# A change to a kernel

A Trainium2 kernel in raw Bass. Each change is traced through the code before it is run; then its result is given, and at the end why.

## The inputs

From the reference program:

~~~python
D_MODEL = 1024
BATCH = 1
SEQ = 512
DEPTH = 2
PLE_DIM = 256
ROPE_THETA = 500000.0
MAX_POS_OFFSET = 4096
A_HEAD_DIM = 64
A_HEADS = D_MODEL // (2 * A_HEAD_DIM)
A_ROT = A_HEAD_DIM // 4
A_PATTERNS = ((128, 1), (512, 4), (2048, 16))
B_HEADS = D_MODEL // 128
B_Q_LORA = 3 * D_MODEL // 8
B_KV_LORA = D_MODEL // 4
B_NOPE = 64
B_ROPE = 32
B_V = 64
C_HEAD_DIM = 64
C_HEADS = D_MODEL // (2 * C_HEAD_DIM)
C_ROT = C_HEAD_DIM // 4
D_FF = 256 * math.ceil(8 * D_MODEL / 3 / 256)
CONV_WIDTH = 3
Q_BLOCK = 128
LN_EPS = 1e-5
RMS_EPS = 1e-6
NEG_INF = -1e30
N_AB = (DEPTH + 1) // 2
N_C = DEPTH // 2
ALPHA = (2 * DEPTH) ** 0.25
BETA = (8 * DEPTH) ** -0.25
A_WIDTH = A_HEADS * A_HEAD_DIM
AB_IN = 3 * A_WIDTH + B_Q_LORA + B_KV_LORA + B_ROPE
AB_MIX = A_WIDTH + B_HEADS * B_V
C_QK = C_HEADS * 2 * C_HEAD_DIM
C_MIX = C_HEADS * 2 * C_HEAD_DIM
N_BRANCH = 4
BRANCH_WIDTH = D_MODEL // N_BRANCH
HEAD_DIM = 64
NSA_HEADS = BRANCH_WIDTH // HEAD_DIM
NSA_CMP_LEN = 32
def setup_inputs(seed=0):
    out = dict(first_inputs(seed))
    for name, value in second_inputs(seed + 1).items():
        if name != "x":
            out[name + "_2"] = value
    return out
def setup_inputs(seed=0):
    import zlib
    import numpy as np
    out = dict(_drawn_inputs(seed))
    spreads = {}
    factors = {'ab_q_norm': 8.0,
     'ab_kv_norm': 8.0,
     'c_subln': 8.0,
     'ffn_conv_b': 7.645,
     'cmp_pos_2': 5.358,
     'cmp_b1_2': 21.996,
     'cmp_b2_2': 8.0}
    for name, (base, spread) in spreads.items():
        noise = np.random.default_rng([zlib.crc32(name.encode()), seed]).standard_normal(out[name].shape)
        drawn = base * np.exp(spread * noise) if base else spread * noise
        out[name] = __import__('jax').numpy.asarray(drawn.astype(out[name].dtype))
    for name, factor in factors.items():
        out[name] = (out[name] * factor).astype(out[name].dtype)
    return out
~~~

## The kernel

This version passes the check below. Parts that the changes do not touch are left out, as marked.

~~~python
import math
from contextlib import ExitStack
import numpy as np
import concourse.bass as bass
from concourse import mybir
F32 = mybir.dt.float32
F32R = mybir.dt.float32r
BF16 = mybir.dt.bfloat16
I32 = mybir.dt.int32
ALU = mybir.AluOpType
ACT = mybir.ActivationFunctionType
AX_X = mybir.AxisListType.X
P = 128
S = 512
D = 1024
KD = D // P
ST = S // P
DEPTH = 2
HD = 64
A_HEADS = 8
B_HEADS, B_NOPE, B_ROPE, B_QK = 8, 64, 32, 96
# ... lines 22 to 33 left out
RING = 2
# ... lines 35 to 39 left out
        for key in keys:
            self.add(key)
    def add(self, key):
        assert key not in self.value, key
# ... lines 44 to 70 left out
BLOCKS = block_plan()
AT = {key: n for n, key in enumerate(BLOCKS)}
# ... lines 73 to 83 left out
TABS = {}
# ... lines 85 to 91 left out
NTABS = _at
# ... lines 93 to 97 left out
def weight_stream(a):
# ... lines 99 to 104 left out
    for n, key in enumerate(BLOCKS):
        kind, at = key[0], key[1:]
# ... lines 107 to 125 left out
        elif kind == "vC":
            half, i = divmod(at[0], 4)
# ... lines 128 to 132 left out
        elif kind in ("gate", "up"):
            put(n, _tile(a["ffn_w_" + kind][at[0]][:, P * at[1]:P * at[1] + P]))
        elif kind == "down":
            layer, half, i = at
# ... lines 137 to 205 left out
        for lo in range(0, P, width):
# ... lines 207 to 217 left out
def table_pack():
# ... lines 219 to 232 left out
    for lo in range(0, P, B_ROPE):
# ... lines 234 to 242 left out
    half = HD // 8
    inv = np.float32(ROPE_THETA) ** (-np.arange(half, dtype=np.float32) / np.float32(half))
    full = np.zeros(P, np.float32)
    for lo in (0, HD):
# ... lines 247 to 287 left out
def attention_units():
    units = [("A", j) for j in range(A_HEADS // 2)] + [("B", j) for j in range(B_HEADS // 2)]
# ... lines 290 to 296 left out
UNITS = attention_units()
# ... lines 298 to 307 left out
ROPES = rope_jobs()
ROPES_1 = len(ROPES) - 5 * DEPTH
ROPE_AT = {key: n for n, key in enumerate(ROPES)}
# ... lines 311 to 320 left out
PLE_BANK, GATE_BANK = (4, 6, 0, 1), (5, 7, 2, 3)
# ... lines 322 to 324 left out
def build(nc, dram, out):
    ctx = ExitStack()
    with ctx:
        def sb(name, shape, dt=F32):
# ... lines 329 to 344 left out
        work = sb("work", [P, 6, S])
# ... lines 346 to 362 left out
        banks = ctx.enter_context(nc.psum_tensor("bank", [P, 8, S], F32))
        psum = [banks[:, i, :] for i in range(8)]
# ... lines 365 to 375 left out
        def parts(name, kb, *shape, base=region_at):
            size = 4 * int(np.prod(shape))
            return [nc.alloc_sbuf_tensor_at(f"{name}_{part}", [P, *shape], F32R, offset=base + int(1024 * kb) + i * size)
                    for i, part in enumerate(("hi", "lo"))]
# ... lines 380 to 384 left out
        LATE_KB = REGION - (NTABS - TABS["cos2"]) / KB
        late = place(LATE_KB, NTABS - TABS["cos2"])
# ... lines 387 to 391 left out
        perm_a, perm_b = tab("perm_a", P), tab("perm_b", P)
        inv_count = tab("inv_count", 2 * S).rearrange("p (t s) -> p t s", t=2)
        moving = parts("moving", 0, KD, S)
        moving_c = parts("moving_c", 32, KD, S)
# ... lines 396 to 406 left out
        qk_a = place(64, 8, S)
# ... lines 408 to 412 left out
        cos_a, sin_a = rope_a[:, 0, :], rope_a[:, 1, :]
        cos_b, sin_b = place(116, S), place(118, S)
        qk_c = place(64, 16, S)
        v_c = place(96, ST, KD * P)
        square = place(64, KD, S)
        hid_kb = 2 * KF
        hid = parts("hid", 32, KF, S)
# ... lines 420 to 422 left out
        square_sum, late_sum, drift = (place(120 + 2 * j, S) for j in range(3))
        square_late = place(0, 4, S)
        gained = parts("gained", 80, KD, S)
        p_in_t = place(40 + 2 * hid_kb, 2, S)
        p_parts = parts("p", 0, 2, S, base=prob_at)
        rope_parts = parts("rope", 4, 2, S, base=prob_at)
        sig_p = place(96, KD, S)
        kcvc = prob[:, 0, :]
        blocks_x = prob[:, 1:3, :].rearrange("p t (l n) -> p (t l) n", n=CMP_N)
        blocks = nc.alloc_sbuf_tensor_at("blocks", [P, CMP_LEN, 2, 2, CMP_N], F32R, offset=region_at + 32 * 1024)
        hid_sum = place(116.5, 2, 2 * CMP_N)
        pool_u, pool_a, pool_b = (place(32 + i * 2 * (PAD + S) / KB, 2, PAD + S) for i in range(3))
# ... lines 435 to 458 left out
        full = [sem(f"slot{i}_full") for i in range(RING)]
# ... lines 460 to 464 left out
        half_done, block_done = sem("half_done"), sem("block_done")
# ... lines 466 to 469 left out
        v_stored = sem("v_stored")
        rope_raw, rope_split, rope_perm, roped = sem("rope_raw"), sem("rope_split"), sem("rope_perm"), sem("roped")
        rope_freed, rope_sined = sem("rope_freed"), sem("rope_sined")
        lat_raw, qb_stored, kb_stored = sem("lat_raw"), sem("qb_stored"), sem("kb_stored")
        squared, summed, std_ready, normed = sem("squared"), sem("summed"), sem("std_ready"), sem("normed")
        scored, maxed, exped, scaled = sem("scored"), sem("maxed"), sem("exped"), sem("scaled")
# ... lines 476 to 495 left out
        T = {}
# ... lines 497 to 558 left out
        def done(key):
            return AT[key] + 1
        def both(parts, at):
            return parts[0][at], parts[1][at]
        @block.sync
        def _(sp):
# ... lines 565 to 576 left out
            for n in range(len(BLOCKS) // RING * RING, len(BLOCKS)):
                sp.wait_ge(split_ready, 2 * (n - RING + 1))
                sp.dma_start(ring[:, n % RING, :], dram["weights"][n]).then_inc(full[n % RING], 16)
# ... lines 580 to 584 left out
        def _(pe):
            def half_of(n, h):
                pe.wait_ge(split_ready, 2 * n + (h + 1))
            def arrived(key, h=0):
                half_of(AT[key], h)
                return both(w_parts, np.s_[:, AT[key] % RING, :])
            def passes(bank, lhs, rhs, start, stop):
                pe.matmul(bank, lhs[0], rhs[0], start=start, stop=False, skip_group_check=True)
                pe.matmul(bank, lhs[0], rhs[1], start=False, stop=False, skip_group_check=True)
                return pe.matmul(bank, lhs[1], rhs[0], start=False, stop=stop, skip_group_check=True)
            def cols_of(pair, lo, n):
                return pair[0][:, lo:lo + n], pair[1][:, lo:lo + n]
            def project(key, bank, rhs, ready=None, halfway=None):
                w = arrived(key)
                for k in range(KD):
                    if k == KD // 2:
                        mm.then_inc(half_done, 1)
                        if halfway:
                            halfway()
                        arrived(key, 1)
                    if ready:
                        pe.wait_ge(parts_ready, T["parts"][ready + (k,)])
                    mm = passes(bank, cols_of(w, k * P, P), rhs(k), k == 0, k == KD - 1)
# ... lines 608 to 613 stand in the diff
                    half_of(first + h, 0)
                for k in range(KD):
                    if k == KD // 2:
                        for h in range(2):
                            half_of(first + h, 1)
                    pe.wait_ge(parts_ready, T["parts"][ready + (k,)])
                    for h in range(2):
                        mm = passes(two_banks[h], cols_of(w[h], k * P, P), moved(k), k == 0, k == KD - 1)
                        if k == KD - 3:
                            mm.then_inc(half_done, 1)
                        if k == KD - 1:
                            mm.then_inc(block_done, 1)
            def project_third(key, bank, part):
                w = arrived(key)
                for j in range(8 * part, 8 * part + 8):
                    k, p = divmod(j, 3)
                    if j == 12:
                        mm.then_inc(half_done, 1)
                        arrived(key, 1)
                    mm = pe.matmul(bank, cols_of(w, k * P, P)[p == 2], moved(k)[p == 1], start=(j == 0), stop=(j == 23),
# ... lines 634 to 649 stand in the diff
            def tokens_values(keys, lhs, banks, width, per, ready=None):
                for i, key in enumerate(keys):
                    w = arrived(key)
                    if ready:
                        pe.wait_ge(parts_ready, T["parts"][ready + (i * per + per - 1,)])
                    for j in range(per):
                        if j == per // 2:
                            mm.then_inc(half_done, 1)
                            arrived(key, 1)
                        for st in range(ST):
                            k = i * per + j
                            mm = passes(banks[st], cols_of(lhs(k), st * P, P), cols_of(w, j * width, width), k == 0,
                                        k == len(keys) * per - 1)
                    mm.then_inc(block_done, 1)
            def scores(u, i, q, k, extra, causal=False):
# ... lines 665 to 671 left out
                for more in extra(u):
                    for c in range(2):
                        o, lhs, rhs = more(at[c], u, c, i)
                        mm = pe.matmul(o, lhs, rhs, start=False, stop=True, skip_group_check=True)
                mm.then_inc(scored, 1)
            def heads_in_pairs(units, q, k, v, extra, causal=False, seed=None, between=None, last_rope=None,
# ... lines 678 to 703 left out
                for u, i in turns[:AHEAD]:
# ... lines 705 to 707 left out
                    if last_rope and i == 0:
                        turn_pairs(last_rope, perm_a, P)
                        pe.wait_ge(rope_freed, ROPE_AT[last_rope] + 1)
                if last_rope:
                    pe.wait_ge(roped, ROPE_AT[last_rope] + 1)
                if opened:
                    opened()
                for n, (u, i) in enumerate(turns):
# ... lines 716 to 726 left out
                    if between:
                        between(n)
                    if n >= 2:
                        u, h = halves[n // 2 - 1]
# ... lines 731 to 737 stand in the diff
                    if t == 0:
                        pe.wait_ge(pt_stored, TURN_AT[(u, ST - 1)] + 1)
                        pe.wait_ge(attended, g - 1)
                    mm = pe.matmul(psum[6 + g % 2], v(u, t), pt[:, g % 2, t, :], start=(t == 0), stop=(t == ST - 1),
                                   skip_group_check=True)
                    if t == ST - 1:
                        mm.then_inc(weighed, 1)
# ... lines 745 to 753 stand in the diff
                    t = TURN_AT[(u, i)]
                    pe.wait_ge(scaled, 2 * t + 2)
                    pe.wait_ge(pt_stored, t - 1)
# ... lines 757 to 762 stand in the diff
                    values(units[-1], i)
            def shift_of(i):
# ... lines 765 to 871 left out
            def mixer_a():
                tokens_values([("vA", i) for i in range(4)], moved, [psum[i][:] for i in range(4)], S, 2, ready=("x", 0))
                pe.wait_ge(inputs_in, 16 * N_INPUTS)
                for n in range(5):
                    if n < 4:
                        pe.wait_ge(v_stored, T["v"][("A", n)])
                    else:
                        pe.wait_ge(lat_raw, 1)
                    project(("lat", n), psum[n % 4][:], moved)
                w = arrived(("kpe", 0))
                pe.wait_ge(lat_raw, 2)
                for k in range(KD):
                    if k == 5:
                        arrived(("kpe", 0), 1)
                    mm = passes(psum[1][0:B_QK, :], cols_of(w, k * B_QK, B_QK), moved(k), k == 0, k == KD - 1)
# ... lines 887 to 893 stand in the diff
                        pe.wait_ge(rope_freed, ROPE_AT[("kpe",)] + 1)
                    else:
                        pe.wait_ge(lat_raw, 5 if t == 0 else t + 1)
                    turn_last = (lambda: turn_pairs(("qkA", t - 1), perm_a, P)) if t else (
                        lambda: turn_pairs(("kpe",), perm_b, B_QK))
                    project(("qkA", t), psum[t % 4][:], moved, halfway=turn_last)
# ... lines 900 to 902 left out
            def mixer_b():
                pe.wait_ge(parts_ready, T["parts"][("lat", 4)])
                for i in range(3):
                    w = arrived(("qup", i))
                    for c in range(2):
                        n = 2 * i + c
                        if n >= 4:
                            pe.wait_ge(attended, GROUP_AT[("A", n - 2)] + 1)
                        for k in range(3):
                            if 3 * c + k == 4:
                                mm.then_inc(half_done, 1)
# ... lines 914 to 919 left out
                for j in range(4):
                    if j == 2:
                        mm.then_inc(half_done, 1)
                        arrived(("kvk", 0), 1)
                    if j < 2:
                        pe.wait_ge(rope_freed, ROPE_AT[("qB", j)] + 1)
                    else:
                        pe.wait_ge(qb_stored, 2 * j - 2)
                    for k in range(2):
                        lo = j * 2 * P + k * P
                        mm = passes(psum[j][:], cols_of(w, lo, P), moved(3 + k), k == 0, k == 1)
                mm.then_inc(block_done, 1)
                pe.wait_ge(roped, ROPE_AT[("qB", 1)] + 1)
                pe.wait_ge(qb_stored, 8)
                tokens_values([("kvv", 0)], lambda k: moved(3 + k), [psum[4 + i][:] for i in range(4)], S, 2)
# ... lines 935 to 946 stand in the diff
                def k(u, c):
                    return qk_a[half(c), 4 + u[1], :] if u[0] == "A" else k_b[0:B_QK, 2 * u[1] + c, :]
# ... lines 949 to 963 stand in the diff
                        pe.wait_ge(rope_freed, ROPE_AT[("qkC", t - 4)] + 1)
                    if t == 4:
                        pe.wait_ge(v_stored, T["v"][("C", 5)])
                    project(("qkC", t), psum[C_BANK[t]][:], moved_c,
                            halfway=(lambda: turn_pairs(("qkC", t - 1), perm_a, P)) if t else None)
            def heads_c():
# ... lines 970 to 976 stand in the diff
                    mm = pe.matmul(psum[g][rows, :], ones[:, 0:32], square[:, n, :], start=True, stop=True)
                    if n % 4 == 3:
# ... lines 979 to 993 left out
            def compress(layer, i):
                if i == 0:
                    pe.wait_ge(parts_ready, T["parts"][("blocks", layer)])
                w = arrived(("w1", layer, i))
                for l in range(8):
                    if l == 4:
                        mm.then_inc(half_done, 1)
# ... lines 1001 to 1095 left out
            def heads_second(layer):
                half = lambda c: slice(HD * c, HD * c + HD)
# ... lines 1098 to 1103 left out
                def gate_third(n):
                    t, part = divmod(n, 3)
# ... lines 1106 to 1126 left out
                heads_in_pairs([u for u in UNITS if len(u) == 3 and u[1] == layer], q, k, v, extra, causal=True, seed=seed,
                               between=gate_third, second=conv_read, opened=pools_read)
# ... lines 1129 to 1193 left out
        def _(act):
# ... lines 1195 to 1199 left out
            def raw(job, dst, src, scale=1.0, bias=None):
                if bias is None:
                    ins = act.activation(dst, src, ACT.Copy, scale=scale)
                else:
                    ins = act.activation(dst, src, ACT.Identity, bias=bias, scale=scale)
                ins.then_inc(rope_raw, 1)
            def raw_upper(job, src, scale=1.0):
                g = ROPE_AT[job]
                if g >= 2:
                    act.wait_ge(rope_perm, g - 1)
                act.activation(rope_parts[0][0:src.shape[0], g % 2, :], src, ACT.Copy, scale=scale).then_inc(rope_raw, 1)
            def upper(key, dst, src):
                act.activation(dst, src, ACT.Copy).then_inc(hi_ready, 1)
            def values(keys, blk, dst, src):
                act.wait_ge(block_done, done(blk))
                for i, _ in enumerate(keys):
                    act.activation(dst(i), src(i), ACT.Copy).then_inc(v_stored, 1)
            def deviation(key, bank, count, eps, buf):
                act.wait_ge(summed, T["summed"][key])
                act.activation(std[:, buf, :], bank[:], ACT.Sqrt, bias=eps, scale=1.0 / count).then_inc(std_ready, 1)
            def attention(units, causal=False, masked=False, between=None):
                turns = [(u, i) for u in units for i in range(ST)]
                def copy_turned(u, i):
                    t = TURN_AT[(u, i)]
                    act.wait_ge(turned, t + 1)
                    kt, lo = i + 1 if causal else ST, i % 2 * P
                    act.activation(pt_half[:, i // 2, :, 0:kt, lo:lo + P],
                                   banks[:, 4:6, 0:kt * P].rearrange("p c (k q) -> p c k q", k=kt),
                                   ACT.Copy).then_inc(pt_stored, 1)
                for n, (u, i) in enumerate(turns):
                    t = TURN_AT[(u, i)]
                    w = (i + 1) * P if causal else S
                    for c in range(2):
                        act.wait_ge(maxed, 2 * t + c + 1)
                        if c == 0 and t >= 2:
                            act.wait_ge(turned, t - 1)
                        p, at = prob[:, 2 * (t % 2) + c, 0:w], 2 * (t % 4) + c
                        act.activation(p, p if masked else psum[2 * (t % 2) + c][:, 0:w], ACT.Exp, bias=negmax[:, at:at + 1],
                                       scale=-1.0 if masked else 1.0, accum_out=rowsum[:, at:at + 1]).then_inc(exped, 1)
                    if between:
                        between(n)
                    if n:
                        copy_turned(*turns[n - 1])
                copy_turned(*turns[-1])
                if between:
                    between(len(turns) + 1)
            def attention_c(units):
                turns = [(u, i) for u in units for i in range(ST)]
                def copy_turned(u, i):
# ... lines 1249 to 1252 left out
                    act.activation(pt[:, g % 2, :, i * P:i * P + P], psum[4 + t % 2].rearrange("p (k q) -> p k q", k=ST),
                                   ACT.Copy).then_inc(pt_stored, 1)
                def finish(u):
                    g = GROUP_AT[u]
                    act.wait_ge(weighed, g + 1)
                    act.activation(mix[:, u[1], :], psum[6 + g % 2], ACT.Copy).then_inc(attended, 1)
                    act.activation(square[:, u[1], :], psum[6 + g % 2], ACT.Square).then_inc(squared, 1)
                act.activation(table_in[:, 0:1], col("eps_ln"), ACT.Exp)
                for n, (u, i) in enumerate(turns):
# ... lines 1262 to 1265 left out
                    for c in range(2):
                        act.wait_ge(maxed, 2 * t + c + 1)
# ... lines 1268 to 1273 stand in the diff
                for at in turns[-3:]:
                    copy_turned(*at)
                for u in units[-2:]:
# ... lines 1277 to 1280 left out
            def setup():
# ... lines 1282 to 1299 left out
                act.activation(angle[:, :, :], rest[:, :, :], ACT.Sin, scale=0.5).then_inc(setup_act, 1)
                act.wait_ge(setup_dve, SETUP["lam_sums"])
                act.activation(neg_lam[:, 2:4], neg_lam[:, 0:2], ACT.Exp).then_inc(setup_act, 1)
            def mixer_a():
                act.wait_ge(constants_bf, 3)
                for n in range(5):
                    act.wait_ge(block_done, done(("lat", n)))
                    act.activation(lat[:, n, :], psum[n % 4][:], ACT.Copy).then_inc(lat_raw, 1)
                    act.wait_ge(lat_raw, n + 1)
# ... lines 1309 to 1315 stand in the diff
                        deviation(("lat", 0), psum[6], Q_LORA, col("eps_rms"), 0)
                        deviation(("lat", 1), psum[7], KV_LORA, col("eps_rms"), 1)
            def mixer_b():
                act.wait_ge(block_done, done(("qup", 0)))
                for r in range(2):
                    raw_upper(("qB", r), psum[r][:], B_QK ** -0.5)
                for h in range(B_HEADS):
                    act.wait_ge(block_done, done(("qup", 1 + h // 4)))
                    bank = psum[2 + h // 2 if h < 4 else 4 + h // 2]
                    act.activation(q_b[0:B_NOPE, h, :], bank[HD * (h % 2):HD * (h % 2) + HD, :], ACT.Copy,
                                   scale=B_QK ** -0.5).then_inc(qb_stored, 1)
                act.wait_ge(block_done, done(("kvk", 0)))
                for h in range(B_HEADS):
                    act.activation(k_b[0:B_NOPE, h, :], psum[h // 2][HD * (h % 2):HD * (h % 2) + HD, :],
                                   ACT.Copy).then_inc(kb_stored, 1)
                values(range(4), ("kvv", 0), lambda i: v_ab[:, i, :], lambda i: psum[4 + i])
            def split_mix(layer, last, tiles):
                act.wait_ge(block_done, done(last))
# ... lines 1334 to 1336 left out
            def scaled_ahead(i):
                tiles = z_ffn if i % 2 else z
                act.wait_ge(block_done, done(("down", i // 2, 0, 0) if i % 2 else ("mixout", i // 2, 0)))
                if i % 2:
                    act.wait_ge(x_joined, i // 2 + 1)
                for n in range(direct(i), KD):
                    act.activation(tiles[:, n, :], x[:, n, :], ACT.Copy, scale=ALPHA).then_inc(prescaled, 1)
            def norm_squares(i):
                src = z_ffn if i % 2 else z
# ... lines 1346 to 1373 left out
            def feed_forward(i):
# ... lines 1375 to 1378 left out
                with act.Fori(0, KF // 2) as it:
                    for par in range(2):
# ... lines 1381 to 1383 left out
                        act.activation(conv_t[:, par, :], psum[par][:], ACT.Identity,
                                       scale=cols[:, bass.ds(2 * it + w1, 1)],
# ... lines 1386 to 1389 left out
                        act.activation(hid[0][:, 2 * it + par, :], gelu_t[:, par, :], ACT.Copy).then_inc(hid_hi, 1)
            def per_layer(layer):
                for n in range(KD):
                    act.wait_ge(block_done, done(("plegate", layer, n)))
# ... lines 1394 to 1398 left out
                if layer == 0:
                    upper_x(KD - 1)
                    act.wait_ge(parts_ready, T["parts"][("p", 0)])
                    load_p(1)
                else:
                    act.wait_ge(parts_ready, T["parts"][("p", 1)])
                    act.dma_start(late, dram["tables"][:, TABS["cos2"]:NTABS]).then_inc(late_in, 16)
            def upper_x(n):
                act.wait_ge(x_ple, n + 1)
                upper(("x", 1, n), moving_c[0][:, n, :], x[:, n, :])
# ... lines 1409 to 1422 stand in the diff
                attention_c([u for u in UNITS if u[0] == "C"])
                for g in range(2):
                    deviation(("C", g), psum[g], P, col("eps_ln"), g)
                split_mix(1, ("qkC", 15), range(C_HEADS))
            def gain(i, n):
# ... lines 1428 to 1431 left out
                if i < DEPTH:
                    act.activation(gained[0][:, n, :], x[:, n, :], ACT.Copy,
                                   scale=col("norm2_g", KD * i + n)).then_inc(hi_ready, 1)
# ... lines 1435 to 1442 left out
            def store(dst, src, func=ACT.Copy, **more):
                act.activation(dst, src, func, **more).then_inc(stored, 1)
            def project_second(layer):
                at = lambda key: act.wait_ge(block_done, done(key))
# ... lines 1447 to 1500 left out
                for g in range(4):
                    act.wait_ge(spread, 6 * layer + g + 3)
                    rows = slice(HD * (g % 2), HD * (g % 2) + HD)
                    store(mix[rows, 2 + g // 2, :], psum[4 + g][rows, :],
                          scale=col("pool_scale", 2 * layer + g // 2, rows))
# ... lines 1506 to 1547 left out
        def _(dve):
            linked = [0]
            def link(ins):
                linked[0] += 1
                ins.then_inc(link_dve, 1)
                dve.wait_ge(link_dve, linked[0])
            def rope_first(job, bank, tile, cos, scale=1.0):
                g, rows = ROPE_AT[job], tile.shape[0]
                hi, lo = (part[0:rows, g % 2, :] for part in rope_parts)
                dve.wait_ge(rope_raw, g + 1)
                dve.scalar_tensor_tensor(out=lo, in0=bank, scalar=scale, in1=hi.bitcast(F32), op0=ALU.mult,
# ... lines 1559 to 1567 stand in the diff
                dve.wait_ge(rope_freed, g + 1)
                for out, at in outs or [(tile, slice(0, rows))]:
                    ins = dve.tensor_tensor(out, bank[at], tile[at], ALU.add)
                ins.then_inc(roped, 1)
            def rope(job, tile, rows, cos, sin, n=S, outs=None):
                g = ROPE_AT[job]
                dve.wait_ge(rope_perm, g + 1)
# ... lines 1575 to 1579 left out
                ins.then_inc(roped, 1)
            def lower(key, pair, src):
                dve.wait_ge(hi_ready, T["parts"][key])
                dve.tensor_tensor(pair[1], src, pair[0].bitcast(F32), ALU.subtract).then_inc(parts_ready, 1)
# ... lines 1584 to 1603 left out
            def attention(units, evacuate, causal=False, masked=False, gate=None, first=()):
                turns = [(u, i) for u in units for i in range(ST)]
                def normalised(u, i):
                    t = TURN_AT[(u, i)]
                    at = 2 * (t % 4)
                    w = (i + 1) * P if causal else S
                    dve.wait_ge(exped, 2 * t + 2)
                    link(dve.reciprocal(rownorm[:, at:at + 2], rowsum[:, at:at + 2]))
                    for c in range(2):
                        p, by = prob[:, 2 * (t % 2) + c, 0:w], rownorm[:, at + c:at + c + 1]
                        g = gate(u, c, i) if gate else None
                        dve.tensor_scalar(p, p, by, g, ALU.mult, ALU.bypass if g is None else ALU.mult).then_inc(scaled, 1)
                def finish(u):
                    g = GROUP_AT[u]
                    dve.wait_ge(weighed, g + 1)
                    dve.tensor_copy(evacuate(u), out_bank(u)).then_inc(attended, 1)
                pending = [step if type(step) is tuple else (0, step) for step in first]
                for n, (u, i) in enumerate(turns):
                    t = TURN_AT[(u, i)]
                    w = (i + 1) * P if causal else S
                    b, at = 2 * (t % 2), 2 * (t % 4)
                    dve.wait_ge(scored, t + 1)
                    if masked:
                        if t >= 2:
                            dve.wait_ge(turned, t - 1)
                        for c in range(2):
                            dve.tensor_tensor_reduce(
                                out=prob[:, b + c, :], in0=psum[b + c], in1=log_count[:, i, :], scale=-1.0, scalar=3.0e38,
                                op0=ALU.add, op1=ALU.min, accum_out=negmax[:, at + c:at + c + 1]).then_inc(maxed, 1)
                    else:
                        dve.tensor_reduce(negmax[:, at:at + 2], banks[:, b:b + 2, 0:w], AX_X, ALU.max,
                                          negate=True).then_inc(maxed, 2)
                    if n:
                        normalised(*turns[n - 1])
                    before = units[max(n // ST - 1, 0)]
                    if i == 3 and n > ST and before[0] != "slc":
                        finish(before)
                    elif pending and pending[0][0] <= n:
                        pending.pop(0)[1]()
                normalised(*turns[-1])
                finish(units[-1])
                for _, step in pending:
                    step()
            def setup():
# ... lines 1648 to 1683 left out
                dve.tensor_copy(perm_r[:, 0, :], perm_a)
                dve.tensor_copy(perm_r[:, 1, :], perm_b)
                dve.tensor_copy(ident_bf[:], ident).then_inc(constants_bf, 1)
                dve.tensor_copy(tri_bf[:], masks_in[:, S:S + P]).then_inc(constants_bf, 1)
                dve.tensor_copy(cmp_bias_bf[:], masks_in[:, 0:S]).then_inc(constants_bf, 1)
                dve.wait_ge(constants_bf, 3)
# ... lines 1690 to 1696 stand in the diff
                        rope_second(("qkA", t - 1), qk_a[:, t - 1, :], sin_a)
                        steps[t - 1]()
                    rope_first(("qkA", t), psum[t % 4][:], qk_a[:, t, :], cos_a, HD ** -0.5 if t < 4 else 1.0)
            def mixer_b():
                for r in range(2):
                    rope_first(("qB", r), psum[r][:], q_rope[:, r, :], cos_b, B_QK ** -0.5)
                for r in range(2):
                    outs = [(q_b[B_NOPE:B_QK, 4 * r + c, :], slice(B_ROPE * c, B_ROPE * c + B_ROPE)) for c in range(4)]
                    rope_second(("qB", r), q_rope[:, r, :], sin_b, outs)
            def latent_norms():
                steps = []
                for j, (name, lo, hi) in enumerate((("q_norm", 0, 3), ("kv_norm", 3, 5))):
                    def invert(j=j):
                        dve.wait_ge(std_ready, T["std"][("lat", j)])
                        inverse(rstd[:, j, :], std[:, j, :], slice(0, P))
                    steps.append(invert)
                    for n in range(lo, hi):
                        def scale(n=n, j=j, gain=col(name, n - lo)):
                            dve.scalar_tensor_tensor(out=lat[:, n, :], in0=lat[:, n, :], scalar=gain,
                                                     in1=rstd[:, j, :], op0=ALU.mult, op1=ALU.mult).then_inc(normed, 1)
                        steps.append(scale)
                return steps
            def split_here(key, n, src):
                dve.tensor_copy(moving[0][:, n, :], src).then_inc(hi_ready, 1)
                lower(key, both(moving, np.s_[:, n, :]), src)
            def mixed_steps():
                def split(n):
                    dve.wait_ge(block_done, done(("kvv", 0)))
                    dve.wait_ge(attended, GROUP_AT[("A" if n < 4 else "B", n % 4)] + 1)
# ... lines 1726 to 1732 stand in the diff
                            dve.wait_ge(block_done, done(("qkA", 7)))
                            dve.wait_ge(normed, T["normed"][("lat", 4)])
                        split_here(("lat", n), n, lat[:, n, :])
                    steps.append(split)
                for j in range(B_HEADS // 2):
                    def spread(j=j):
                        dve.wait_ge(roped, ROPE_AT[("kpe",)] + 1)
# ... lines 1740 to 1746 left out
            def heads_ab(kind):
                if kind == "A":
                    dve.wait_ge(later_in, 16 * N_LATER)
                attention([u for u in UNITS if u[0] == kind], lambda u: mix[:, (0 if u[0] == "A" else 4) + u[1], :],
                          masked=kind == "A", first=latent_steps() if kind == "A" else mixed_steps())
# ... lines 1752 to 1761 left out
            def add_squares(i, n):
# ... lines 1763 to 1765 left out
                src = square_late[:, n - 4, :] if i % 2 and n >= 4 else psum[4 + n % 2][:]
# ... lines 1767 to 1821 left out
            def norm(i):
# ... lines 1823 to 1827 left out
                def lower_biased(n):
                    hi, lo = both(moving, np.s_[:, n, :])
# ... lines 1830 to 1834 left out
                early, ahead = (2, 3) if i % 2 else (0, 1)
# ... lines 1836 to 1866 left out
            def join_parts():
                for n in range(KD):
                    hi, lo = both(moving, np.s_[:, n, :])
# ... lines 1870 to 1897 left out
            def per_layer(layer):
                for n in range(KD):
                    dve.wait_ge(ple_sig, KD * layer + n + 1)
                    dve.wait_ge(block_done, done(("pleproj", layer, n // 4)))
                    bank = psum[PLE_BANK[n % 4]][:]
                    dve.tensor_tensor(bank, sig_p[:, n, :], bank, ALU.mult).then_inc(ple_term, 1)
                    dve.wait_ge(ple_term, KD * layer + n + 1)
                    dve.tensor_tensor(x[:, n, :], x[:, n, :], bank, ALU.add).then_inc(x_ple, 1)
# ... lines 1906 to 1913 left out
                else:
                    lower_x(KD - 1)
# ... lines 1916 to 1922 stand in the diff
            def heads_c():
                turns = [(u, i) for u in UNITS if u[0] == "C" for i in range(ST)]
# ... lines 1925 to 1937 left out
                for n, turn in enumerate(turns):
                    t = TURN_AT[turn]
                    dve.wait_ge(scored, t + 1)
# ... lines 1941 to 1951 stand in the diff
                blend(last)
                for g in range(2):
# ... lines 1954 to 1966 left out
            def lower_gained(i, n):
                hi, lo = both(gained, np.s_[:, n, :])
                dve.wait_ge(hi_ready, T["parts"][("gained", i, n)])
# ... lines 1970 to 2001 left out
            def project_second(layer):
# ... lines 2003 to 2038 left out
                hi, lo = decay_q1[:, :], mix[:, 6, :]
# ... lines 2040 to 2098 left out
            def convolution_steps(layer):
                steps = []
# ... lines 2101 to 2123 left out
            def merge(layer):
# ... lines 2125 to 2132 left out
                with dve.Fori(0, KD // 4) as it:
                    for d in range(4):
# ... lines 2135 to 2147 left out
                        hi, lo = both(acc, np.s_[:, 4 * it + d, :])
# ... lines 2149 to 2173 left out
        def _(pool):
# ... lines 2175 to 2212 left out
            def split_up_to(lo, hi):
                even = min(-(-lo // RING) * RING, hi)
                for n in range(lo, even):
                    split(n % RING, n, (16 * (n // RING) + 16, n - RING + 1))
                whole = max(hi // RING * RING, even)
                if whole > even:
                    split_blocks(even, whole)
                for n in range(whole, hi):
                    split(n % RING, n, (16 * (n // RING) + 16, n - RING + 1))
            for s in range(RING):
                split(s, s)
            at = RING
# ... lines 2225 to 2232 stand in the diff
                    n = AT[("w1", layer, i)]
                    split_up_to(at, n)
                    split_w1(n)
                    at = n + 1
            split_up_to(at, len(BLOCKS))
# ... lines 2238 to 2248 left out
~~~

## The check

Each version is built for the chip and then run in the instruction-level simulator with its race detector on. The run must end, and the outputs must be finite and agree with the reference within bounds. A version can fail by a data race, a semaphore race, a deadlock, NaN or inf, wrong values, a read of memory that it has not written, or a refusal by the build. The simulator fills memory that was never written with NaN and refuses most reads of bytes that still belong to an earlier tile.

## Change 1, to the kernel above

~~~diff
--- before.py
+++ after.py
@@ -608,6 +608,11 @@
                 mm.then_inc(block_done, 1)
             def moved(k):
                 return both(moving, np.s_[:, k, :])
+            def project_half(key, bank, rhs, h):
+                w = arrived(key, h)
+                for k in range(h * KD // 2, (h + 1) * KD // 2):
+                    mm = passes(bank, cols_of(w, k * P, P), rhs(k), k == 0, k == KD - 1)
+                mm.then_inc((half_done, block_done)[h], 1)
             def project_pair(first, two_banks, ready):
                 w = [both(w_parts, np.s_[:, (first + h) % RING, :]) for h in range(2)]
                 for h in range(2):
@@ -634,16 +639,18 @@
                                    skip_group_check=True)
                 if part == 2:
                     mm.then_inc(block_done, 1)
-            def turn_pairs(job, matrix, rows, raw=None, n=S):
+            def turn_pairs(job, matrix, rows, raw=None, n=S, late_bank=None):
                 g = ROPE_AT[job]
                 if g >= 2:
                     pe.wait_ge(roped, g - 1)
-                bank = psum[4 + g % 2][0:rows, 0:n]
+                bank = (psum[4 + g % 2] if late_bank is None else late_bank)[0:rows, 0:n]
                 if g >= ROPES_1:
                     pe.wait_ge(rope_raw, g + 1)
                     pe.matmul(bank, matrix[0:rows, 0:rows], raw, start=True, stop=True).then_inc(rope_perm, 1)
                     return
                 pe.wait_ge(rope_split, g + 1)
+                if late_bank is not None:
+                    pe.wait_ge(rope_freed, g + 1)
                 lhs = perm_r[0:rows, 0 if matrix is perm_a else 1, 0:rows]
                 pe.matmul(bank, lhs, rope_parts[0][0:rows, g % 2, :], start=True, stop=False)
                 pe.matmul(bank, lhs, rope_parts[1][0:rows, g % 2, :], start=False, stop=True).then_inc(rope_perm, 1)
@@ -731,7 +738,7 @@
                         values(u, h, tiles_of(h, n % 2))
                 u, h = halves[-1]
                 values(u, h, [*tiles_of(h, 0), *tiles_of(h, 1)])
-            def heads_blended(units, q, k, v):
+            def heads_blended(units, q, k, v, rhs):
                 turns = [(u, i) for u in units for i in range(ST)]
                 def values(u, t):
                     g = GROUP_AT[u]
@@ -745,9 +752,10 @@
                 for u, i in turns[:ST - 1]:
                     scores(u, i, q, k, lambda u: [])
                     if i == 0:
-                        turn_pairs(("qkC", 15), perm_a, P)
-                        pe.wait_ge(rope_freed, ROPE_AT[("qkC", 15)] + 1)
-                pe.wait_ge(roped, ROPE_AT[("qkC", 15)] + 1)
+                        turn_pairs(("qkC", 14), perm_a, P)
+                        pe.wait_ge(rope_freed, ROPE_AT[("qkC", 14)] + 1)
+                pe.wait_ge(roped, ROPE_AT[("qkC", 14)] + 1)
+                project_half(("qkC", 15), psum[7][:], rhs, 0)
                 for n, (u, i) in enumerate(turns):
                     if n + ST - 1 < len(turns):
                         scores(*turns[n + ST - 1], q, k, lambda u: [])
@@ -757,6 +765,12 @@
                     for kt in range(ST):
                         mm = pe.transpose(psum[4 + t % 2][:, kt * P:kt * P + P], blend_slot(t, 0)[:, kt * P:kt * P + P], ident)
                     mm.then_inc(turned, 1)
+                    if n == 0:
+                        project_half(("qkC", 15), psum[7][:], rhs, 1)
+                    elif n == 2:
+                        turn_pairs(("qkC", 15), perm_a, P, late_bank=psum[7])
+                    elif n == 2 * ST:
+                        pe.wait_ge(roped, ROPE_AT[("qkC", 15)] + 1)
                     if n >= ST:
                         values(turns[n - ST][0], i)
                 for i in range(ST):
@@ -887,7 +901,7 @@
                     if k == 5:
                         mm.then_inc(half_done, 1)
                 mm.then_inc(block_done, 1)
-                for t in range(8):
+                for t in range(7):
                     if t >= 4:
                         pe.wait_ge(rope_freed, ROPE_AT[("qkA", t - 4)] + 1)
                     elif t == 1:
@@ -935,12 +949,11 @@
             def heads_ab(kind):
                 if kind == "A":
                     pe.wait_ge(v_stored, T["v"][("A", 3)])
-                    pe.wait_ge(roped, ROPE_AT[("qkA", 6)] + 1)
+                    pe.wait_ge(roped, ROPE_AT[("qkA", 5)] + 1)
                     pe.wait_ge(constants_bf, 3)
                 else:
                     pe.wait_ge(kb_stored, 8)
                     pe.wait_ge(kpe_spread, B_HEADS // 2)
-                    pe.wait_ge(v_stored, T["v"][("B", 3)])
                 half = lambda c: slice(HD * c, HD * c + HD)
                 def q(u, c):
                     return qk_a[half(c), u[1], :] if u[0] == "A" else q_b[0:B_QK, 2 * u[1] + c, :]
@@ -949,15 +962,28 @@
                 def v(u, t, c):
                     lo = HD * (2 * u[1] + c)
                     return v_ab[:, t, lo:lo + HD]
+                def opened():
+                    if kind == "A":
+                        project_half(("qkA", 7), psum[7][:], moved, 0)
+                    else:
+                        pe.wait_ge(v_stored, T["v"][("B", 3)])
+                def last_keys(n):
+                    if n == 0:
+                        project_half(("qkA", 7), psum[7][:], moved, 1)
+                    elif n == 2:
+                        turn_pairs(("qkA", 7), perm_a, P, late_bank=psum[7])
+                    elif n == 5:
+                        pe.wait_ge(roped, ROPE_AT[("qkA", 7)] + 1)
                 heads_in_pairs([u for u in UNITS if u[0] == kind], q, k, v, lambda u: [],
-                               last_rope=("qkA", 7) if kind == "A" else None)
+                               last_rope=("qkA", 6) if kind == "A" else None, opened=opened,
+                               between=last_keys if kind == "A" else None)
             def mixer_c():
                 moved_c = lambda k: both(moving_c, np.s_[:, k, :])
                 for half in range(2):
                     pe.wait_ge(x_ple, KD if half else KD - 2)
                     tokens_values([("vC", 4 * half + i) for i in range(4)], moved_c,
                                   [psum[4 * (1 - half) + i][:] for i in range(4)], S, 2, ready=("x", 1))
-                for t in range(16):
+                for t in range(15):
                     if t < 4:
                         pe.wait_ge(v_stored, T["v"][("C", t + 2 if t < 2 else t + 4)])
                     else:
@@ -970,7 +996,8 @@
                 pe.wait_ge(roped, ROPE_AT[("qkC", 13)] + 1)
                 half = lambda c: slice(HD * c, HD * c + HD)
                 heads_blended([u for u in UNITS if u[0] == "C"], lambda u, c: qk_c[half(c), u[1], :],
-                              lambda u, c: qk_c[half(c), 8 + u[1], :], lambda u, t: v_c[:, t, u[1] * P:u[1] * P + P])
+                              lambda u, c: qk_c[half(c), 8 + u[1], :], lambda u, t: v_c[:, t, u[1] * P:u[1] * P + P],
+                              lambda k: both(moving_c, np.s_[:, k, :]))
                 for n in range(C_HEADS):
                     g, rows = n // 4, slice(32 * (n % 4), 32 * (n % 4) + 32)
                     pe.wait_ge(squared, T["squared"][("C", n)])
@@ -1268,6 +1295,9 @@
                         at = 2 * (t % 4) + c
                         act.activation(blend_slot(t, c), psum[2 * (t % 2) + c], ACT.Exp, bias=negmax[:, at:at + 1],
                                        accum_out=rowsum[:, at:at + 1]).then_inc(exped, 1)
+                    if n == 2:
+                        act.wait_ge(block_done, done(("qkC", 15)))
+                        raw_upper(("qkC", 15), psum[7][:])
                     if i == 3 and n > 2 * ST:
                         finish(units[n // ST - 2])
                 act.activation(table_in[:, 1:2], col("eps_ln"), ACT.Sqrt)
@@ -1309,7 +1339,7 @@
                     act.activation(lat_square[:, n, :], lat[:, n, :], ACT.Square).then_inc(squared, 1)
                 act.wait_ge(block_done, done(("kpe", 0)))
                 raw_upper(("kpe",), psum[1][0:B_QK, :])
-                for t in range(8):
+                for t in range(7):
                     act.wait_ge(block_done, done(("qkA", t)))
                     raw_upper(("qkA", t), psum[t % 4][:], HD ** -0.5 if t < 4 else 1.0)
                     if t == 0:
@@ -1409,14 +1439,18 @@
             def heads_ab(kind):
                 if kind == "A":
                     act.activation(table_in[:, 0:1], col("eps_ln"), ACT.Exp)
-                attention([u for u in UNITS if u[0] == kind], masked=kind == "A")
+                def last_keys(n):
+                    if n == 2:
+                        act.wait_ge(block_done, done(("qkA", 7)))
+                        raw_upper(("qkA", 7), psum[7][:])
+                attention([u for u in UNITS if u[0] == kind], masked=kind == "A", between=last_keys if kind == "A" else None)
             def mixer_c():
                 for half in range(2):
                     act.wait_ge(block_done, done(("vC", 4 * half + 3)))
                     for st in range(ST):
                         act.activation(v_c[:, st, S * half:S * half + S], psum[4 * (1 - half) + st][:],
                                        ACT.Copy).then_inc(v_stored, 1)
-                for t in range(16):
+                for t in range(15):
                     act.wait_ge(block_done, done(("qkC", t)))
                     raw_upper(("qkC", t), psum[C_BANK[t]][:], HD ** -0.5 if t < 8 else 1.0)
             def heads_c():
@@ -1559,9 +1593,9 @@
                                          op1=ALU.subtract).then_inc(rope_split, 1)
                 dve.scalar_tensor_tensor(out=tile, in0=bank, scalar=scale, in1=cos, op0=ALU.mult,
                                          op1=ALU.mult).then_inc(rope_freed, 1)
-            def rope_second(job, tile, sin, outs=None):
+            def rope_second(job, tile, sin, outs=None, late_bank=None):
                 g, rows = ROPE_AT[job], tile.shape[0]
-                bank = psum[4 + g % 2][0:rows, :]
+                bank = (psum[4 + g % 2] if late_bank is None else late_bank)[0:rows, :]
                 dve.wait_ge(rope_perm, g + 1)
                 dve.tensor_tensor(bank, bank, sin, ALU.mult).then_inc(rope_sined, 1)
                 dve.wait_ge(rope_sined, g + 1)
@@ -1690,7 +1724,7 @@
             def mixer_a():
                 rope_first(("kpe",), psum[1][0:B_QK, :], kpe[0:B_QK, :], cos_b[0:B_QK, :])
                 steps = latent_norms()
-                for t in range(8):
+                for t in range(7):
                     if t == 0:
                         rope_second(("kpe",), kpe[0:B_QK, :], sin_b[0:B_QK, :])
                     else:
@@ -1726,7 +1760,9 @@
                     split_here(("mix", 0, n), n, mix[:, n, :])
                 return [(0 if n < 4 else ST * (n - 3) + 4, lambda n=n: split(n)) for n in range(KD)]
             def latent_steps():
-                steps = [lambda: rope_second(("qkA", 7), qk_a[:, 7, :], sin_a)]
+                steps = [(0, lambda: rope_second(("qkA", 6), qk_a[:, 6, :], sin_a)), (1, latent_norms()[6]),
+                         (2, lambda: rope_first(("qkA", 7), psum[7][:], qk_a[:, 7, :], cos_a)),
+                         (4, lambda: rope_second(("qkA", 7), qk_a[:, 7, :], sin_a, late_bank=psum[7]))]
                 for n in range(5):
                     def split(n=n):
                         if n == 0:
@@ -1916,7 +1952,7 @@
             def lower_x(n):
                 lower(("x", 1, n), both(moving_c, np.s_[:, n, :]), x[:, n, :])
             def mixer_c():
-                for t in range(16):
+                for t in range(15):
                     if t:
                         rope_second(("qkC", t - 1), qk_c[:, t - 1, :], sin_a)
                     rope_first(("qkC", t), psum[C_BANK[t]][:], qk_c[:, t, :], cos_a, HD ** -0.5 if t < 8 else 1.0)
@@ -1941,11 +1977,15 @@
                     dve.tensor_reduce(negmax[:, 2 * (t % 4):2 * (t % 4) + 2], banks[:, 2 * (t % 2):2 * (t % 2) + 2, :], AX_X, ALU.max,
                                       negate=True).then_inc(maxed, 2)
                     if n == 0:
-                        rope_second(("qkC", 15), qk_c[:, 15, :], sin_a)
+                        rope_second(("qkC", 14), qk_c[:, 14, :], sin_a)
                     if n >= 2:
                         blend(n - 2)
                     if n >= 1:
                         invert(n - 1)
+                    if n == 2:
+                        rope_first(("qkC", 15), psum[7][:], qk_c[:, 15, :], cos_a)
+                    elif n == 4:
+                        rope_second(("qkC", 15), qk_c[:, 15, :], sin_a, late_bank=psum[7])
                 last = len(turns) - 1
                 blend(last - 1)
                 invert(last)
@@ -2225,8 +2265,9 @@
             for key, between in ((("gate", 0, 0), lambda: recentre(0)), (("pleproj", 0, 0), lambda: recentre(1)),
                                  (("mixout", 1, 0), lambda: scale_first([u for u in UNITS if u[0] == "C"])),
                                  (("gate", 1, 0), lambda: recentre(2)), (("pleproj", 1, 0), lambda: recentre(3))):
-                split_up_to(at, AT[key] + RING)
-                at = AT[key] + RING
+                ahead = 1 if key[0] == "mixout" else RING
+                split_up_to(at, AT[key] + ahead)
+                at = AT[key] + ahead
                 between()
             for layer in range(DEPTH):
                 for i in range(4):
~~~

### Trace

1. The diff in order:
- `project_half` is new: half of a block into one bank, incrementing `half_done` or `block_done`.
- `turn_pairs` gains `late_bank` and, for it, a wait on `rope_freed`.
- `heads_blended` ropes qkC 14 first, projects qkC 15 into bank 7 in two halves, turns it at n=2 and waits for `roped` at n=8.
- PE `mixer_a` and `mixer_c` loops shrink to 7 and 15.
- PE `heads_ab` waits on qkA 5, and adds `opened` and `last_keys` with bank 7; the B `v_stored` wait moves into `opened`.
- ACT adds `raw_upper` of qkC 15 and qkA 7 at n=2; its mixer loops shrink.
- DVE `rope_second` gains `late_bank`; `latent_steps` gets turn numbers and `latent_norms()[6]`; `heads_c` adds rope steps at n=2 and n=4.
- Pool splits one block ahead of `scale_first` instead of two.

2. Block counting. `project_half` with h=0 covers k=0..3 and increments `half_done`; h=1 covers k=4..7 and increments `block_done`. That equals `project`, which increments `half_done` on the k=3 matmul. `start` is true only at k=0 and `stop` only at k=7. Matmuls issued between the halves go to other banks, so bank 7 keeps its written bits. The order of blocks in the stream is unchanged.

3. Does Pool starve? Splitting block n waits on the count n-1. For mixout(1,0), directly after qkC 15, this means qkC 14 is done. The second mixout block would need qkC 15, whose last half follows the first transposes, and those need blended tiles. With `ahead = 1` Pool reaches `scale_first` without it. `even = min(-(-lo // RING) * RING, hi)` then handles either parity of the next start. Closed.

4. Latent norms. The list is invert, three scales, invert, two scales: seven steps, 0..6. The mixer now runs t=1..6, so steps 0..5, and index 6 is scale of lat 4, run at n=1. The first split waits on `done(("qkA", 7))` and normed lat 4, so `moving` is not overwritten while the late projection reads it.

5. Bank 7 in A. Before it, `deviation(("lat", 1), psum[7], ...)` reads the bank. DVE step 4 waits on its `std_ready` before later `rope_freed` increments, and PE waits for freed and roped qkA 6 before half 0. The `mixer_b` waits on A 2 and A 3 for its chunks 4 and 5 agree with group outputs in banks 6 and 7 alternately. Unit 1 takes `halves[2]`, at n=6; the `roped` wait is at n=5. Bank 7 closes. In C the first group is number 8, in bank 6, and unit 1 starts at n=8 under the new wait.

6. Score banks in A. Waiting on roped qkA 5 frees banks 0 and 1 (t=4, 5). qkA 6 is in bank 2, and `rope_freed` for it stands before scores of turn 1. Unit 3 alone reads `qk_a[:, 7, :]`, turns 12 and later, after n=5.

7. Is there a cycle at n=2 in A? DVE publishes `maxed` for turn 2, normalises turn 1, then in `rope_first` waits for `rope_raw`. ACT sends it after exp of turn 2, which needs `turned` of 1 only, and after block qkA 7, finished by PE at `between(0)`. PE then turns at n=2 with scaled of turn 2 coming from DVE n=3, past `rope_first`. DVE n=4 waits `rope_perm`, sent at PE n=2. No cycle shows.

8. What memory holds the rope parts? `rope_parts = parts("rope", 4, 2, S, base=prob_at)`. Each part has 2*512*4 = 4096 bytes: hi lies at prob_at+4..8 KB, lo at +8..12 KB. A `prob` slot is 512*4 = 2 KB, so slots 2 and 3 lie at +4..8 KB if `prob_at` is the offset of `prob`. The defining line is left out; the name is printed, `p_parts` shares that base, and starting at 4 KB spares exactly slots 0 and 1, the ones turn 0 uses. On that reading hi slot 0 is `prob` slot 2 and hi slot 1 is `prob` slot 3.

9. Did the earlier version keep these apart? DVE's `latent_steps` ran `rope_second` of qkA 7 at n=0, waiting on `rope_perm`, before it issued turn 1's `tensor_tensor_reduce` into slots 2 and 3. So the rope parts were dead before odd turns wrote there. The old schedule respects the overlap.

10. New schedule, A. Turn 1 has t=1: DVE writes slots 2 and 3 at n=1, ACT applies exp in place, DVE normalises at n=2, and PE transposes at its n=1. ACT at n=2 issues `raw_upper(("qkA", 7), psum[7][:])` into one of those slots. Which waits come before it? `maxed` of turn 2, sent before `normalised(turn 1)`; `turned >= 1`, which is turn 0; `block_done` of qkA 7, sent at `between(0)`, before turn 1's transposes; and `rope_perm >= g - 1`, an older job. `copy_turned` of turn 1, with its wait for `turned >= 2`, comes after `between(2)`. Nothing orders the write after DVE's `tensor_scalar` or PE's transpose read of turn 1.

11. The other side is open as well. At n=3 DVE writes turn 3 into slots 2 and 3 after `turned >= 2`, while PE reads hi in `turn_pairs` only at its n=2, after transposing turn 2. No wait on `rope_perm` precedes that write; `rope_second` waits for it only at n=4.

12. C. `blend_slot` and `scale_first` are left out, so whether the late parts, or `moving_c`, meet live blend slots cannot be settled. Layer 0 comes first in any case.

13. Forecast. Counts, ring slots, bank 7 and the wait graph hold. The fault met first is the late qkA 7 hi part, written into `prob` storage still used by turn 1, with no ordering wait. It rests on `prob_at` being the base of `prob`, which the printed aliases support strongly. The race detector should report it before values are compared.

Verdict before the run: it fails with a data race (chance of passing: 23 in 100).

### Result

The version failed with a data race.

~~~text
RaceCondition: Single-core race (core 0)
WRITE(rope_hi_59) without proper synchronization with prior op READ(work) which is PE instruction #470, but this WRITE is only synchronized with PE instructions through #467.
Prior Instruction I-680 :  PE Matmult wait:S[scaled]>=3 out=[dt.float32@bank_set+2048:[[4096, 128], [1, 128]]] in=[dt.float32@tabs_set:[[512, 128], [1, 128]], dt.float32@work_set+1024:[[3072, 128], [1, 128]]] start_tensor_calc=True stop_tensor_calc=True is_transpose=True tile_size=(128, 128) tile_position=(0, 0) 
Current Instruction I-10154 : ACT Activation wait:S[rope_perm]>=7 out=[dt.float32r@rope_hi_59_set:[[1024, 128], [1, 512]]] in=[dt.float32@bank_set+3584:[[4096, 128], [1, 512]], 0, 1, 0] func=ActivationFunctionType.Copy  update:S[rope_raw]++1
~~~

## Trying a fix

Step 10 found it: the `rope_hi_59` write waits for `rope_perm` 7, not for PE #470, the `work` transpose behind `scaled` 3. Both late jobs, qkC 15 too, need storage outside `work`; tile 7 of `moving` or `moving_c` is spent at `block_done`, sparing new waits.

~~~diff
--- before.py
+++ after.py
@@ -427,4 +427,10 @@
         p_parts = parts("p", 0, 2, S, base=prob_at)
         rope_parts = parts("rope", 4, 2, S, base=prob_at)
+        def rope_pair_of(job, rows):
+            if job == ("qkA", 7):
+                return both(moving, np.s_[0:rows, KD - 1, :])
+            if job == ("qkC", 15):
+                return both(moving_c, np.s_[0:rows, KD - 1, :])
+            return both(rope_parts, np.s_[0:rows, ROPE_AT[job] % 2, :])
         sig_p = place(96, KD, S)
         kcvc = prob[:, 0, :]
@@ -653,6 +659,7 @@
                     pe.wait_ge(rope_freed, g + 1)
                 lhs = perm_r[0:rows, 0 if matrix is perm_a else 1, 0:rows]
-                pe.matmul(bank, lhs, rope_parts[0][0:rows, g % 2, :], start=True, stop=False)
-                pe.matmul(bank, lhs, rope_parts[1][0:rows, g % 2, :], start=False, stop=True).then_inc(rope_perm, 1)
+                hi, lo = rope_pair_of(job, rows)
+                pe.matmul(bank, lhs, hi, start=True, stop=False)
+                pe.matmul(bank, lhs, lo, start=False, stop=True).then_inc(rope_perm, 1)
             def tokens_values(keys, lhs, banks, width, per, ready=None):
                 for i, key in enumerate(keys):
@@ -1235,5 +1242,5 @@
                 if g >= 2:
                     act.wait_ge(rope_perm, g - 1)
-                act.activation(rope_parts[0][0:src.shape[0], g % 2, :], src, ACT.Copy, scale=scale).then_inc(rope_raw, 1)
+                act.activation(rope_pair_of(job, src.shape[0])[0], src, ACT.Copy, scale=scale).then_inc(rope_raw, 1)
             def upper(key, dst, src):
                 act.activation(dst, src, ACT.Copy).then_inc(hi_ready, 1)
@@ -1588,5 +1595,5 @@
             def rope_first(job, bank, tile, cos, scale=1.0):
                 g, rows = ROPE_AT[job], tile.shape[0]
-                hi, lo = (part[0:rows, g % 2, :] for part in rope_parts)
+                hi, lo = rope_pair_of(job, rows)
                 dve.wait_ge(rope_raw, g + 1)
                 dve.scalar_tensor_tensor(out=lo, in0=bank, scalar=scale, in1=hi.bitcast(F32), op0=ALU.mult,
~~~

The late parts now lie in tiles whose last projection read precedes ACT's `block_done` wait. In layer 0 the latent splits fill tiles 0 to 4 only, and DVE rewrites tile 7 in B, after `rope_perm`. No semaphore count or allocation changes. The risk is layer 1: a left-out placement could reuse `moving_c` during C, or the first race hid another fault. Passing is more likely than not. Chance of passing: 72 in 100.

The patched version passed the check.

The run confirms that the late parts in tile 7 pass in both layers; the patched version was not run on a chip. The patch cures the fault: the qkA 7 parts leave the attention scratch, no wait is added, and the late projections stay. The try says of storage outside `work`: "Both late jobs, qkC 15 too, need" it. For qkC 15 that guesses at the left-out `blend_slot`: no message showed a fault there, and no run tested that move alone.

## Why change 1 failed

The deciding rule, from the message, is that a write must be ordered after prior reads of the same bytes. Before the change, the `rope_perm` wait at n=0 ended the late job before turn 1 took those bytes.

A chip would be harmed too (not run). Apart from the race, DVE overwrites hi with turn 3 before `normalised` of turn 2. PE's turn-2 transposes need that `scaled`. Lines 716 to 726 are left out, but if `between(n)` follows the turn's transposes, as the trace takes it, the rope matmul comes after them and PE reads clobbered hi every time.

The trace in hindsight. Steps 8 and 10 decided it: the shared bytes, and no wait that covers turn 1's transposes.

Step 11 is right that no wait holds DVE's write back. On the trace's placing of `between`, the order is even fixed the wrong way, as step 7's own facts imply. The patched version does not have this overwrite, since hi lies in `moving`.

Step 8 rested on the left-out `prob_at`, and step 10 on the unprinted place of the transposes; the message bears both out. Step 12's doubt about C stays open for the old location of the qkC 15 parts: the patched version moves them as well, but no message shows a fault there.

To carry over. When a job moves from before a loop into its turns, list every buffer it uses, scratch included, and check by byte offset which turn's tiles share those bytes. Sharing is safe where waits put the earlier tile's last use before the job's first write, and the job's last read before the next tile's first write.
